# A change to a kernel

A Trainium2 kernel in Tile. Each change is traced through the code before it is run; then its result is given, and at the end why.

## The inputs

From the reference program:

~~~python
D_MODEL = 1024
BATCH = 1
SEQ = 2048
DEPTH = 1
N_ATTN_HEADS = 8
HEAD_DIM = 64
ATTN_WIDTH = N_ATTN_HEADS * HEAD_DIM
DILATED_PATTERNS = ((128, 1), (512, 4), (2048, 16))
SPAN = 128
MAX_DILATION = 16
PAD_MULT = MAX_DILATION * SPAN
LRU_WIDTH = D_MODEL // 2
N_LRU_BLOCKS = 8
LRU_BLOCK = LRU_WIDTH // N_LRU_BLOCKS
CONV_WIDTH = 4
LRU_C = 8.0
MIX_WIDTH = ATTN_WIDTH + LRU_WIDTH
IN_WIDTH = 3 * ATTN_WIDTH + 2 * LRU_WIDTH
D_FF = 4 * D_MODEL
NORM_EPS = 1e-6
kernel_name = "hybrid_dilated_attn_rglru_block"
_drawn_inputs = setup_inputs
def setup_inputs(seed: int = 0) -> dict:
    key = jax.random.key(seed)
    ks = jax.random.split(key, 20)
    f32 = jnp.float32
    def gain(k):
        return 1.0 + 0.05 * jax.random.normal(k, (DEPTH, D_MODEL), f32)
    u = jax.random.uniform(ks[10], (DEPTH, LRU_WIDTH), f32, 0.9, 0.999)
    a0 = u ** (1.0 / LRU_C)
    lru_lambda = jnp.log(a0) - jnp.log1p(-a0)
    return {
        "x": jax.random.normal(ks[0], (BATCH, SEQ, D_MODEL), f32),
        "mix_norm_pre": gain(ks[1]),
        "mix_norm_post": gain(ks[2]),
        "mlp_norm_pre": gain(ks[3]),
        "mlp_norm_post": gain(ks[4]),
        "w_in": jax.random.normal(ks[5], (DEPTH, D_MODEL, IN_WIDTH), f32) * D_MODEL ** -0.5,
        "conv_w": jax.random.normal(ks[6], (DEPTH, CONV_WIDTH, LRU_WIDTH), f32) * CONV_WIDTH ** -0.5,
        "conv_b": 0.01 * jax.random.normal(ks[7], (DEPTH, LRU_WIDTH), f32),
        "w_rgate": jax.random.normal(ks[8], (DEPTH, N_LRU_BLOCKS, LRU_BLOCK, LRU_BLOCK), f32) * LRU_BLOCK ** -0.5,
        "b_rgate": 0.01 * jax.random.normal(ks[9], (DEPTH, LRU_WIDTH), f32),
        "w_igate": jax.random.normal(ks[11], (DEPTH, N_LRU_BLOCKS, LRU_BLOCK, LRU_BLOCK), f32) * LRU_BLOCK ** -0.5,
        "b_igate": 0.01 * jax.random.normal(ks[12], (DEPTH, LRU_WIDTH), f32),
        "lru_lambda": lru_lambda,
        "w_out": jax.random.normal(ks[13], (DEPTH, MIX_WIDTH, D_MODEL), f32) * MIX_WIDTH ** -0.5,
        "w_ff_in": jax.random.normal(ks[14], (DEPTH, D_MODEL, D_FF), f32) * D_MODEL ** -0.5,
        "w_ff_out": jax.random.normal(ks[15], (DEPTH, D_FF, D_MODEL), f32) * D_FF ** -0.5,
    }
def setup_inputs(seed=0):
    import zlib
    import numpy as np
    out = dict(_drawn_inputs(seed))
    spreads = {}
    factors = {'b_rgate': 30.511, 'b_igate': 23.993}
    for name, (base, spread) in spreads.items():
        noise = np.random.default_rng([zlib.crc32(name.encode()), seed]).standard_normal(out[name].shape)
        drawn = base * np.exp(spread * noise) if base else spread * noise
        out[name] = __import__('jax').numpy.asarray(drawn.astype(out[name].dtype))
    for name, factor in factors.items():
        out[name] = (out[name] * factor).astype(out[name].dtype)
    return out
~~~

## The kernel

This version passes the check below. Parts that the changes do not touch are left out, as marked.

~~~python
import collections
import contextlib
import numpy as np
import concourse.bass as bass
import concourse.tile as tile
from concourse import mybir
F32 = mybir.dt.float32
F32R = mybir.dt.float32r
AF = mybir.ActivationFunctionType
ALU = mybir.AluOpType
PSUM = bass.MemoryType.PSUM
DRAM = bass.MemoryType.DRAM
P = 128
S = 2048
D = 1024
KT = D // P
TB = 512
NTB = S // TB
HD = 64
# ... lines 20 to 22 left out
HT = 1024
FT = DFF // P
FC = 2
NC = 4
MR = P // NC
NBH = HT // TB
NQH = HT // P
SQ2PI = 0.7978845608028654
EPS = 1e-6
NEG = -1.0e30
def f32(ap):
    return ap.bitcast(F32)
# ... lines 35 to 38 left out
def split(nc, hi, lo, src, lo_eng=None):
    return (nc.scalar.copy(out=hi, in_=src),
            (lo_eng or nc.vector).tensor_tensor(out=lo, in0=src, in1=f32(hi), op=ALU.subtract))
def rsqrt_mean(nc, pool, ss, k, name, eps, e=None):
# ... lines 43 to 56 left out
    if e is None:
        v.scalar_tensor_tensor(out=r, in0=t, scalar=1.5, in1=r0, op0=ALU.add, op1=ALU.mult)
    else:
        v.tensor_scalar(out=t, in0=t, scalar1=1.5, scalar2=None, op0=ALU.add)
        v.tensor_tensor(out=r, in0=t, in1=r0, op=ALU.mult)
    return r
def sumsq(nc, p, acc, src, name):
    junk = p.tile([P, src.shape[-1]], mybir.dt.bfloat16, tag="junk", bufs=1, name=f"junk_{name}")
    nc.scalar.activation(out=junk, in_=src, func=AF.Square, accum_out=acc)
class Project:
    def __init__(self, tc, p, pa, pl, bank, cst, scr, x, xT, g1, w_in):
        self.tc, self.nc, self.p, self.pa, self.bank, self.cst, self.scr = tc, tc.nc, p, pa, bank, cst, scr
        self.x, self.xT, self.w_in, self.pl, self.norm = x, xT, w_in, pl, {}
        self.h, self.bc, self.lo, self.due = [None] * NBH, [None] * NBH, tc.nc.gpsimd, []
        self.g1 = p.tile([P, KT], F32, tag="g1", name="g1_sb")
        self.g1_d = g1
    def load_w(self, hf, ct, lo_eng=None, px=None):
        nc, p = self.nc, px or self.p
        hi = p.tile([P, KT, P], F32R, tag="wH", bufs=4 if px else 2, name=f"wH{hf}_{ct}")
        lo = p.tile([P, KT, P], F32R, tag="wL", bufs=4 if px else 2, name=f"wL{hf}_{ct}")
        for half in range(2):
# ... lines 78 to 84 stand in the diff
        hi = p.tile([P, KT, P], F32R, tag="wH", bufs=4, name=f"wH0_{ct}")
        lo = p.tile([P, KT, P], F32R, tag="wL", bufs=4, name=f"wL0_{ct}")
        raws = [p.tile([P, KT // 2, P], F32, tag="wraw", bufs=6, name=f"wraw0_{ct}_{i}") for i in range(2)]
        jobs = list(START)
        def weights(k):
            while jobs and jobs[0][0] <= k:
                _, k0, k1 = jobs.pop(0)
                raw = raws[k0 // (KT // 2)][:, k0 % (KT // 2):k0 % (KT // 2) + k1 - k0, :]
                nc.sync.dma_start(out=raw, in_=self.w_in[ct, :, k0:k1, :])
                split(nc, hi[:, k0:k1, :], lo[:, k0:k1, :], raw)
        self.load_x(0, px, weights)
        return hi, lo
    def load_norm(self, tb, px=None):
# ... lines 98 to 101 left out
        ss = p.tile([P, 2, n], F32, tag="ss", bufs=2, name=f"ss{tb}")
        for j in range(n):
            for i in range(parts):
                if px:
                    t = px.tile([P, D], F32, tag="xn", bufs=4, name=f"xn{tb}_{j}")
                else:
                    t = self.pa.tile([P, TB], F32, tag="t512", bufs=3, name=f"xn{tb}_{j}_{i}")
                nc.sync.dma_start(out=t, in_=self.x[tb * TB + j * P:tb * TB + (j + 1) * P, i * w:(i + 1) * w])
                nc.scalar.activation(out=t, in_=t, func=AF.Square, accum_out=ss[:, i, j:j + 1])
        if parts == 2:
            nc.vector.tensor_tensor(out=ss[:, 0, :], in0=ss[:, 0, :], in1=ss[:, 1, :], op=ALU.add)
        self.norm[tb] = rsqrt_mean(nc, p, ss[:, 0, :], n, f"x{tb}", self.cst["eps"], nc.gpsimd if px else None)
# ... lines 114 to 122 stand in the diff
                raw = p.tile([P, TB], F32, tag=f"hL1_{k + SH - KT}", bufs=1, name=f"xr{tb}_{k}")
# ... lines 124 to 142 stand in the diff
        def made(j):
            dg.append((px or self.pa).tile([P, P], F32, tag="dg", bufs=2 if px else 1, name=f"dg{tb}_{j}"))
            nc.vector.tensor_scalar(out=dg[j], in0=self.cst["ident"], scalar1=r[:, j:j + 1], scalar2=None, op0=ALU.mult)
        def spread(j):
            if j == 0:
                pbc.append(self.bank("X", f"pbc{tb}"))
            nc.tensor.matmul(pbc[0][:, j * P:(j + 1) * P], self.cst["ones"], dg[j], start=True, stop=True)
            if j == TB // P - 1:
                nc.scalar.copy(out=bcast, in_=pbc[0])
        for j in range(TB // P):
            if px:
# ... lines 154 to 161 stand in the diff
        pe = self.nc.tensor
        z = self.bank(tag, f"z{hf}_{ct}_{b}")
        for k in range(KT):
            hh, hl = self.h[b][k]
            pe.matmul(z, hi[:, k, :], hh, start=(k == 0), stop=False)
            pe.matmul(z, hi[:, k, :], hl, start=False, stop=False)
            pe.matmul(z, lo[:, k, :], hh, start=False, stop=(k == KT - 1))
            yield z
    def stored(self, kind, hf, pr, b, z):
        nc, p, scr = self.nc, self.p, self.scr
        v, pe = nc.vector, nc.tensor
        n = f"{hf}_{kind}{pr}_{b}"
        cs = slice(b * TB, (b + 1) * TB)
        zn = self.pa.tile([P, TB], F32, tag="t512", bufs=3, name=f"zn{n}")
        if kind == "q":
            v.scalar_tensor_tensor(out=zn, in0=z, scalar=HD ** -0.5, in1=self.bc[b], op0=ALU.mult, op1=ALU.mult)
        else:
            v.tensor_tensor(out=zn, in0=z, in1=self.bc[b], op=ALU.mult)
# ... lines 180 to 190 stand in the diff
            for j in range(TB // P):
# ... lines 192 to 203 stand in the diff
        now = [d for d in self.due if d[0] <= 0]
        self.due = [d for d in self.due if d[0] > 0]
        for _, fn in now:
            fn()
    def stream(self, jobs, between):
        first = {"q": 0, "k": 4, "v": 8, "x": 12, "g": 16}
        jobs = [(int(t[0]), [(t[i], int(t[i + 1])) for i in range(1, len(t), 2)]) for t in jobs.split()]
        tiles = [(hf, kind, i) for hf, ts in jobs for kind, i in ts]
        loaded = {}
        def load():
            if tiles:
                hf, kind, i = tiles.pop(0)
                loaded[hf, kind, i] = self.load_w(hf, first[kind] + i)
        load()
        for hf, ts in jobs:
            for b in range(NBH):
                for kind, i in ts:
                    if b == 0:
                        load()
                    between(hf, kind, i, b)
                    for n, last in enumerate(self.product(hf, first[kind] + i, loaded[hf, kind, i], b)):
                        self.passed()
                        if n < KT - 1:
                            yield
                    if kind in "qkv":
                        self.stored(kind, hf, i, b, last)
                    elif kind == "x":
                        self.convolved(hf, i, b, last, 10)
                    else:
                        self.gated(hf, i, b, last)
                    yield
        while self.due:
            self.passed()
    def recurrent_consts(self, conv_w, conv_b, w_r, b_r, w_i, b_i, lam):
        nc, p = self.nc, self.pl
        v, s, g = nc.vector, nc.scalar, nc.gpsimd
        self.cw = p.tile([P, 4, 4], F32, tag="cw", name="cw")
        nc.gpsimd.dma_start(out=self.cw, in_=conv_w)
        vec = self.vec = {}
        for nm, a in (("cb", conv_b), ("br", b_r), ("bi", b_i), ("lam", lam)):
            vec[nm] = p.tile([P, 4], F32, tag=f"vec_{nm}", name=f"vec_{nm}")
# ... lines 245 to 252 left out
        nl, ab, e, q, q2, hs = [sp[:, i] for i in range(6)]
# ... lines 254 to 266 left out
        self.ncs = p.tile([P, 4], F32, tag="ncs", name="ncs")
        self.pcs = p.tile([P, 4], F32, tag="pcs", name="pcs")
# ... lines 269 to 272 left out
        self.xc, self.open = {}, {}
        self.tail = p.tile([P, 4, 3], F32, tag="tail", name="tail")
        v.memset(self.tail, 0.0)
        self.state = p.tile([P, 4], F32, tag="state", name="state")
        v.memset(self.state, 0.0)
    def begin(self, w, px):
# ... lines 279 to 282 left out
        def followed(c, b, wait):
            self.convolved(0, c, b, z["x", c, b], wait, px)
# ... lines 285 to 295 left out
        self.after(5, first)
        product("x", 0, 1, "P")
        product("g", 0, 1, "P")
        self.after(3, second)
# ... lines 300 to 303 left out
    def convolved(self, hf, c, b, zx, wait, px=None):
        nc, p = self.nc, px if px and c % 2 else self.pl
        v, s = nc.vector, nc.scalar
        n = f"{hf}_{c}_{b}"
# ... lines 308 to 321 stand in the diff
        v, s, pe = nc.vector, nc.scalar, nc.tensor
# ... lines 323 to 353 stand in the diff
        n = f"{hf}_{c}_{b}"
# ... lines 355 to 372 stand in the diff
    nc = tc.nc
    v, s, g, pe = nc.vector, nc.scalar, nc.gpsimd, nc.tensor
    ident = cst["ident"]
    NK = (hf + 1) * HT
    NX = 2 * (hf + 1)
# ... lines 378 to 383 left out
    def transpose_split(blocks, dst_h, dst_l, name):
# ... lines 385 to 387 left out
        split(nc, dst_h, dst_l, t[:, 0:len(blocks) * P])
# ... lines 389 to 395 left out
        tags, bufs, n = (("thA", "tlA"), 1, n) if part == "A" else (("thB", "tlB"), 2, n)
        return [p.tile([P, (8 if hf else n) * P], F32R, tag=t, bufs=bufs, name=f"{t}{hf}") for t in tags]
    def fold(dst, o, pat, **kw):
        t = p.tile([HD, TB], F32, tag="fold", bufs=1, name="fold")
        s.copy(out=t, in_=o[HD:P, :])
        v.tensor_tensor(out=dst, in0=o[0:HD, :].rearrange(pat, **kw), in1=t.rearrange(pat, **kw), op=ALU.add)
    def softmax_rows(st, u, cols, sp, sm, parts, mask, name):
        neg = p.tile([P, len(parts)], F32, tag="neg", bufs=4, name=f"neg{name}")
        for j, (c0, w) in enumerate(parts):
            v.tensor_tensor_reduce(out=sm[:, c0:c0 + w], in0=sp[:, c0:c0 + w], in1=mask[:, mask.shape[-1] - w:],
                                   scale=1.0, scalar=-3.0e38, op0=ALU.add, op1=ALU.max,
# ... lines 407 to 412 left out
        def exps(parts=list(parts)):
            for j, (c0, w) in enumerate(parts):
                s.activation(out=sm[:, c0:c0 + w], in_=sm[:, c0:c0 + w], func=AF.Exp, bias=neg[:, j:j + 1],
                             accum_out=st[:, 1, u, cols[j]:cols[j] + 1])
# ... lines 417 to 423 stand in the diff
        else:
            kh, kl = [p.tile([P, NK], F32R, tag=f"k{x}", bufs=2, name=f"k{x}{n_}") for x in "hl"]
        vb = p.tile([P, NX * NC, P], F32R, tag="vb", bufs=1 + hf, name=f"vb{n_}")
        qa = (pw or p).tile([P, HT], F32R, tag="w" if hf else "qa", bufs=WB if hf else 1, name=f"qa{n_}")
        yield qs, kh, kl, vb, qa
        nc.sync.dma_start(out=f32(qs), in_=f32(scr["q"][hf][pr][u].rearrange("a c t -> c a t")))
        def by_runs():
            for i in range(NBH):
                v.tensor_copy(out=qa[:, i * TB:(i + 1) * TB].rearrange("p (n c m) -> p n c m", c=NC, m=MR), in_=runs(qs)[:, i])
        yield
        for a, t in ((0, kh), (1, kl)):
# ... lines 435 to 446 stand in the diff
        na = pj.tile([P, HT], F32, tag="na", bufs=2, name=f"na{n_}")
        nb = pj.tile([P, HT], F32, tag="nb", bufs=1 + hf, name=f"nb{n_}")
        return st, na, nb
    def values_a(pr):
        n_ = f"{hf}_{pr}"
        va = p.tile([P, NQH + hf, 2 * P], F32R, tag="va", bufs=1, name=f"va{n_}")
        if hf:
            nc.sync.dma_start(out=f32(va[:, 0, :]), in_=f32(scr["v"][0][pr][TB:HT, :].rearrange("(c n m) d -> c m n d", c=NC, m=MR)[:, :, 3]))
        for c in range(NC):
            cs = slice(c * MR, (c + 1) * MR)
            for i in range(NBH):
                t0 = i * TB + c * P
                (g if hf else nc.sync).dma_start(out=f32(va[cs, hf + 4 * i:hf + 4 * i + 4, :]),
                                                 in_=f32(scr["v"][hf][pr][t0:t0 + P, :].rearrange("(n m) d -> m n d", m=MR)))
        return va
    def units(pr):
# ... lines 463 to 466 left out
        def head(u):
            def get(rest=True):
                pair_env()
                if u not in env:
                    env["l", u] = head_loads(pr, u)
                    env[u] = next(env["l", u])
                for _ in env["l", u]:
                    if not rest:
                        break
                else:
                    if "va" not in env:
                        env["va"] = values_a(pr)
                return env[u]
            return get
        def part_a(u, b):
# ... lines 482 to 485 left out
            def scores(b2):
# ... lines 487 to 492 left out
                for j in range(2):
# ... lines 494 to 499 left out
                    dst = sp[:, c0:c0 + w].rearrange("p (n c m) -> p n c m", c=NC, m=MR)
# ... lines 501 to 510 left out
            def turn(b2):
                if "p" not in loc:
                    loc["p"] = probs("A", 8)
                th, tl = loc["p"]
                sm, s0 = loc[b2]
                ts = slice(4 * b2 * P + s0, 4 * (b2 + 1) * P)
                transpose_split([sm[:, i:i + P] for i in range(s0, TB, P)], th[:, ts], tl[:, ts], f"{n_}_{b}_{b2}")
            def values():
                th, tl = loc["p"]
# ... lines 520 to 523 left out
                for i, (kb, c0, c1) in enumerate(keys):
                    j = c0 // (2 * P)
                    dst = o[:, j * P:j * P + c1 - c0]
                    for x in (th, tl):
# ... lines 528 to 533 stand in the diff
            n_ = f"{hf}_{2 * pr + u}"
            row = slice(u * HD, (u + 1) * HD)
            get, loc = head(u), {}
            slots = [(x, i) for x in range(NX) for i in range(2) if x <= 2 * hf + i]
# ... lines 538 to 542 left out
            def scores(i):
                qs, kh, kl, vb, qa = get()
# ... lines 545 to 555 left out
                dst = sp[:, c0:c0 + w].rearrange("p (x m) -> p x m", m=P)
# ... lines 557 to 660 left out
GB = 6
SB = 4
BANKS = {"P": 2, "X": 1, "B": 2, "T": 2, "O": 1}
RINGS = {"A": "PPX", "C": "TTO"}
class Shared:
# ... lines 666 to 668 left out
        return self.px.tile(list(shape), F32, tag="r", bufs=RB, name=name)
    def w(self, name, shape=(P, D)):
        return self.px.tile(list(shape), F32, tag="w", bufs=WB, name=name)
    def pair(self, name, shape):
        return [self.pg.tile(list(shape), F32R, tag=f"f{x}", bufs=GB, name=f"{name}{x}") for x in "HL"]
    def s(self, name, shape, dt=F32):
# ... lines 675 to 681 stand in the diff
        wo[k] = [p.tile([P, D], F32R, tag=f"wo{x}{k}", name=f"wo{x}{hf}_{k}") for x in "HL"]
    for k in order:
        hi, lo = wo[k]
        between()
        with tc.issue_after(cst["load"].ins) if hf else contextlib.nullcontext():
# ... lines 687 to 693 stand in the diff
        self.nc, self.st = nc, p.tile([P, 7], F32, tag="nm", bufs=bufs, name=f"nm_{name}")
        self.first, self.second = self.st[:, 0:1], self.st[:, 1:2]
    def half(self):
        e, st = self.nc.vector, self.st
        e.tensor_scalar(out=st[:, 2:3], in0=self.first, scalar1=1.0 / D, scalar2=EPS, op0=ALU.mult, op1=ALU.add)
        e.tensor_scalar(out=st[:, 3:4], in0=st[:, 2:3], scalar1=-0.5, scalar2=None, op0=ALU.mult)
    def full(self):
        v, st = self.nc.vector, self.st
        ss, c, h, r = self.second, st[:, 4:5], st[:, 5:6], st[:, 6:7]
        self.root = self.nc.scalar.activation(out=c, in_=ss, func=AF.Sqrt, scale=1.0 / D, bias=st[:, 2:3])
        v.tensor_scalar(out=h, in0=ss, scalar1=-0.5 / D, scalar2=st[:, 3:4], op0=ALU.mult, op1=ALU.add)
        v.reciprocal(out=c, in_=c)
        v.scalar_tensor_tensor(out=h, in0=c, scalar=h, in1=c, op0=ALU.mult, op1=ALU.mult)
        v.scalar_tensor_tensor(out=r, in0=h, scalar=1.5, in1=c, op0=ALU.add, op1=ALU.mult)
        return r
def mix_columns(nc, sh, scr, hf, order, t):
    mx = {}
    for g0 in range(0, KT, 4):
        n = f"{hf}_{t}_{g0}"
        hi, lo = sh.pair(f"m{n}", (P, 4, P))
        k0 = order[g0]
# ... lines 715 to 721 left out
        self.nc, self.sh, self.p, self.scr, self.hf, self.wo, self.order, self.x = tc.nc, sh, p, scr, hf, wo, order, x
        self.ahead = self.load(0)
        self.gb = []
        for n, src in (("2", g2), ("3", g3)):
# ... lines 726 to 729 left out
        pe, order = self.nc.tensor, self.order
        o = self.sh.bank("AC"[i], f"m{self.hf}_{t}_{i}")
        ds = slice(i * TB, (i + 1) * TB)
# ... lines 733 to 738 left out
    def load(self, t):
        tt = self.hf * NQH + t
        xt = self.sh.w(f"xt{tt}")
        self.nc.sync.dma_start(out=xt, in_=self.x[tt * P:(tt + 1) * P, :])
        return xt
# ... lines 744 to 748 left out
        half = [slice(i * TB, (i + 1) * TB) for i in range(2)]
# ... lines 750 to 752 left out
        x2 = sh.w(f"x2_{tt}")
# ... lines 754 to 758 left out
        for i, ds in enumerate(half):
# ... lines 760 to 767 left out
        for i, ds in enumerate(half):
# ... lines 769 to 786 left out
        self.nc, self.sh, self.hf, self.H = nc, sh, hf, {}
# ... lines 788 to 793 left out
    def split(self, b, src, cs, e=None):
        return split(self.nc, self.H[b][0][:, :, cs], self.H[b][1][:, :, cs], src[:, :, cs], lo_eng=e)
# ... lines 796 to 798 left out
        th, c = divmod(t, TB // P)
        cs = slice(c * P, (c + 1) * P)
# ... lines 801 to 818 left out
    def sums(self, e, cs):
        (b11, t3), (b21, _) = self.R
        e.tensor_tensor(out=b11[:, :, cs], in0=t3[:, :, cs], in1=b11[:, :, cs], op=ALU.add)
        e.tensor_tensor(out=b21[:, :, cs], in0=b21[:, :, cs], in1=b11[:, :, cs], op=ALU.subtract)
    def late(self, b):
        (t2, _), (t4, b22) = self.R
# ... lines 825 to 841 left out
        raw = []
        f = {}
        def load(f):
            if hf and j < 2:
                return None, None
            t = place[j] if f == 0 and j < 2 else sh.w(f"w1r{n}_{f}", (P, KT, P))
            nc.sync.dma_start(out=t, in_=w1[2 * j + f])
            return t[:, 0:KH], t[:, KH:KT]
# ... lines 850 to 899 left out
        s.copy(out=z11, in_=a)
# ... lines 901 to 904 left out
        s.copy(out=z12, in_=a)
# ... lines 906 to 908 left out
        s.copy(out=z22, in_=a)
# ... lines 910 to 953 left out
    order = ORDER2[hf]
    m_at = {m: i for i, m in enumerate(order)}
    left, right = slice(0, TB), slice(TB, D)
    def factors(m, j):
        parts = load(m, j)
        for hi, lo in parts:
            split_there(nc, hi, lo)
        return [*parts[0], *parts[1]]
    def load(m, j):
        n = f"{hf}_{m}_{j}"
        at = j if hf else (m_at[m] * NJ + j) % 4
        parts = []
        for x, src in (("a", scr["a"][hf][j][:, SCR[m]]),
                       ("b", scr["w2"][j][:, plain[m]] if m in plain else scr["b"][j][:, SCR_B[m]])):
            if at < GB // 2:
                hi, lo = sh.pair(f"{x}{n}", (P, TB))
            elif at < (GB + SB // 2) // 2:
                hi, lo = [sh.s(f"{x}{n}{y}", (P, TB), F32R) for y in "HL"]
            else:
                hi, lo = [p.tile([P, TB], F32R, tag="e", bufs=4 * NJ - 2 * GB - SB, name=f"{x}{n}{y}") for y in "HL"]
            with tc.issue_after(cst["load"].ins) if "load" in cst else contextlib.nullcontext():
                cst["load"] = nc.sync.dma_start(out=f32(lo), in_=src)
            parts.append((hi, lo))
        return parts
# ... lines 978 to 984 left out
        lo, hi = y[t], y[n4 + t]
        dst = {1: lo[:, left], 2: lo[:, left], 6: hi[:, left], 4: hi[:, left], 7: hi[:, right], 5: hi[:, right],
               3: lo[:, right]}[m]
# ... lines 988 to 992 left out
        g4b.append(p.tile([P, D], F32, tag="g4b", name=f"g4b{hf}"))
# ... lines 994 to 996 left out
        x2 = sh.w(f"x2e{tt}")
# ... lines 998 to 1020 left out
        for ds in (left, right):
# ... lines 1022 to 1027 left out
        x2 = load_x2(tt)
# ... lines 1029 to 1037 left out
        for ds in (left, right):
            v.scalar_tensor_tensor(out=y[t][:, ds], in0=y[t][:, ds], scalar=r, in1=x2[:, ds], op0=ALU.mult, op1=ALU.add)
            nc.sync.dma_start(out=out[tt // NC, tt % NC][:, ds], in_=y[t][:, ds])
    g4b, banks = [], {}
    if hf == 0:
        sets = [(m, j) for m in order for j in range(NJ)]
        made, jobs = {}, []
# ... lines 1045 to 1121 left out
def interleave(units, rest, begin, gaps, pause=0):
    ends = []
# ... lines 1124 to 1133 left out
    for pr in range(NP):
        parts, ending, load = units(pr)
# ... lines 1136 to 1139 left out
    for _ in range(8):
# ... lines 1141 to 1145 left out
    for k, (_, turn, values, ending) in enumerate(todo):
# ... lines 1147 to 1183 left out
NJ = FT // 2
KH = KT // 2
ORDER2 = (1, 6, 5, 3, 2, 7, 4), (1, 2, 6, 7, 5, 4, 3)
START = ((0, 0, 2), (1, 2, 4), (3, 4, 8))
def trunk(tc, x, xT, g1, g2, g3, g4, w_in, conv_w, conv_b, w_r, b_r, w_i, b_i, lam, w_out, w1, w2,
# ... lines 1189 to 1191 left out
    def sb(name, side):
        return tc.tile_pool(name=name, bufs=1, side=side, reuse_waits="tile")
    def pp(name, side):
        return tc.tile_pool(name=name, bufs=1, side=side, space=PSUM, reuse_waits="tile")
    order = [4, 5, 6, 7, 0, 1, 2, 3]
    with (
        tc.tile_pool(name="cst", bufs=1, side="left") as c,
        tc.tile_pool(name="scr", bufs=1, space=DRAM) as d,
    ):
        cst = {}
        cst["ident"] = c.tile([P, P], F32, name="ident")
        nc.gpsimd.dma_start(out=cst["ident"], in_=ident_d)
        cst["sel"] = c.tile([P, NC + MR], F32, name="sel")
        nc.gpsimd.dma_start(out=cst["sel"], in_=sel_d)
        cst["ones"] = c.tile([P, P], F32, name="ones")
        nc.vector.memset(cst["ones"], 1.0)
        cst["eps"] = c.tile([P, 1], F32, name="eps")
# ... lines 1209 to 1213 left out
        scr = {
# ... lines 1215 to 1218 left out
            "mix": [d.tile([KT, P, HT], F32, name=f"smix{hf}") for hf in range(2)],
            "x2": [d.tile([P, D], F32, name=f"sx2{i}") for i in range(S // P)],
            "a": [[d.tile([P, 7, TB], F32, name=f"sa{hf}_{j}") for j in range(NJ)] for hf in range(2)],
            "b": [d.tile([P, 4, TB], F32, name=f"sb{j}") for j in range(NJ)],
            "w2": [d.tile([P, 3, TB], F32, name=f"sw2{j}") for j in range(NJ)],
            "f": {(j, m): d.tile([2, P, TB], F32, name=f"sf{j}_{m}") for j in AHEAD for m in AHEAD[j]},
            "wout": [d.tile([P, D], F32, name=f"swo{k}") for k in range(KT)],
        }
        per = contextlib.ExitStack()
        banks = per.enter_context(pp("banks", "left"))
        turn = collections.Counter()
        def bank(tag, name):
            if tag in RINGS:
                turn[tag] += 1
# ... lines 1233 to 1240 stand in the diff
            lst = contextlib.ExitStack()
            pl = lst.enter_context(sb("lru", "left"))
            pj = Project(tc, p1, p1a, pl, bank, cst, scr, x, xT, g1, w_in)
            pj.recurrent_consts(conv_w, conv_b, w_r, b_r, w_i, b_i, lam)
            xst = contextlib.ExitStack()
            px = xst.enter_context(sb("x0", "right"))
            w = {12: pj.load_start(12, px)}
            w[16] = pj.load_w(0, 16, nc.vector, px)
            w[13] = pj.load_w(0, 13, nc.vector, px)
            pj.load_norm(0, px)
            w[17] = pj.load_w(0, 17, nc.gpsimd, px)
            pj.load_x(1, px)
            pj.load_norm(1, px)
            with tc.manual_schedule(engines={mybir.EngineType.PE}):
                pj.begin(w, px)
            pj.load_norm(2, px)
            pj.load_norm(3, px)
            copies = [(scr["wout"][k], w_out[k]) for k in order]
            for j in range(NJ):
                copies += [(scr["w2"][j][:, 0], w2[2 * j][:, 0:TB]),
                           (scr["w2"][j][:, 1:3], w2[2 * j + 1].rearrange("p (a d) -> p a d", a=2))]
            def between(hf, kind, i, b):
                if (hf, kind, i, b) in NEWX:
# ... lines 1264 to 1291 stand in the diff
        sh.px = per.enter_context(sb("px", "left"))
        def half(hf, wo, mx):
            with contextlib.ExitStack() as st:
                F = Factors(nc, sh, hf, st.enter_context(sb(f"hA{hf}", "left")))
                h2 = {}
                po = st.enter_context(sb(f"op{hf}", "left"))
                with contextlib.nullcontext():
                    place = [po.tile([P, 4, TB], F32, name="place1")] if hf else [
                        po.tile([P, KT, P], F32, name=f"place0_{j}") for j in range(2)]
                    op = OutProj(tc, sh, po, scr, hf, wo, order, x, g2, g3)
                    def columns(t):
                        F.columns(cst["ident"], t, h2.pop(t))
                    for t in range(NQH):
# ... lines 1305 to 1313 left out
                    F.tiles(st.enter_context(sb(f"hB{hf}", "right")), F.LATE)
# ... lines 1315 to 1322 left out
                    made = F.done
                    for step in (1, "T2", 0, "T4", 1, "T1", 0, 1, "B22"):
                        with tc.issue_after(made[0].ins), tc.issue_after(made[1].ins):
                            if step in F.LATE:
                                made = F.late(step)
                            else:
                                next(pairs[step])
                                made = made if hf else sh.made
                end = mlp_in_rest(pairs)
                next(end)
            return end
        def run_all(steps):
            for _ in steps:
                pass
        with per, tc.manual_schedule(engines={mybir.EngineType.PE}):
            end = half(0, wo, ready)
            with sb("y0", "left") as p:
                rest = mlp_out(tc, sh, p, cst, scr, 0, w2, g4, out)
# ... lines 1341 to 1347 stand in the diff
                run_all(rest)
                with tc.issue_after(cst["load"].ins):
                    ready = [mix_columns(nc, sh, scr, 1, order, t) for t in range(2)]
            end = half(1, wo, ready)
            with sb("y1", "left") as p:
                rest = mlp_out(tc, sh, p, cst, scr, 1, w2, g4, out)
                next(rest)
# ... lines 1355 to 1365 stand in the diff
    run = np.arange(P).reshape(MR, NC).T.reshape(-1)
    dist = run[:, None] + P - np.concatenate([run, run + P])[None, :]
    mask_a = np.where((dist >= 0) & (dist <= P), 0.0, NEG).astype(np.float32)
    dist = np.arange(P)[:, None] + 3 * P - np.arange(4 * P)[None, :]
    mult = ((dist >= 0) & (dist <= P)) * 1 + ((dist >= 0) & (dist % 4 == 0))
# ... lines 1371 to 1373 left out
    return np.eye(P, dtype=np.float32), sel, mask_a, mask_b
def _layout(inp):
    a = {k: np.asarray(t) for k, t in inp.items()}
    col = lambda t, n: t.reshape(n, P).T
    blk = lambda t: t.reshape(4, 2, HD, HD).transpose(1, 2, 0, 3)
# ... lines 1379 to 1396 left out
    arrays, args = {}, []
# ... lines 1398 to 1406 left out
~~~

## The check

Each version is built for the chip and then run in the instruction-level simulator with its race detector on. The run must end, and the outputs must be finite and agree with the reference within bounds. A version can fail by a data race, a semaphore race, a deadlock, NaN or inf, wrong values, a read of memory that it has not written, or a refusal by the build. The simulator fills memory that was never written with NaN and refuses most reads of bytes that still belong to an earlier tile. Tile gives a tile its slot at its first write; tiles of one tag take their slots in the order in which the code first writes them, while other ready work may be reordered; a deadlock over slots is found when the kernel is built.

## Change 1, to the kernel above

~~~diff
--- before.py
+++ after.py
@@ -78,7 +78,11 @@
             k0 = half * (KT // 2)
             raw = (px or self.pa).tile([P, KT // 2, P], F32, tag="wraw", bufs=6 if px else 2, name=f"wraw{hf}_{ct}_{half}")
             nc.sync.dma_start(out=raw, in_=self.w_in[ct, :, k0:k0 + KT // 2, :])
-            split(nc, hi[:, k0:k0 + KT // 2, :], lo[:, k0:k0 + KT // 2, :], raw, lo_eng=lo_eng or self.lo)
+            args = hi[:, k0:k0 + KT // 2, :], lo[:, k0:k0 + KT // 2, :], raw, lo_eng or self.lo
+            if px:
+                split(nc, *args)
+            else:
+                self.split_later(8 + 2 * half, *args)
         return hi, lo
     def load_start(self, ct, px):
         nc, p = self.nc, px
@@ -114,9 +118,10 @@
     def load_x(self, tb, px=None, also=None):
         nc, p = self.nc, self.p
         cs = slice(tb * TB, (tb + 1) * TB)
-        row = []
+        row = self.h[tb % NBH] = []
         b = tb % NBH
-        for k in range(KT):
+        raws = {}
+        def load(k):
             if k < KT - SH:
                 raw = p.tile([P, TB], F32, tag=f"hL{b}_{k + SH}", bufs=1, name=f"xr{tb}_{k}")
             elif px and not b:
@@ -124,19 +129,30 @@
             elif px:
                 raw = px.tile([P, TB], F32, tag="xl", bufs=2, name=f"xr{tb}_{k}")
             else:
-                raw = self.pa.tile([P, TB], F32, tag="wraw", bufs=2, name=f"xr{tb}_{k}")
+                raw = self.pa.tile([P, TB], F32, tag="t512", bufs=3, name=f"xr{tb}_{k}")
             nc.sync.dma_start(out=raw, in_=self.xT[k, :, cs])
-            if tb == 0 and k == 0:
-                nc.sync.dma_start(out=self.g1, in_=self.g1_d)
+            raws[k] = raw
+        def upper(k):
             hi = p.tile([P, TB], F32R, tag="hH", bufs=2 * KT, name=f"hH{tb}_{k}")
             lo = p.tile([P, TB], F32R, tag=f"hL{b}_{k}", bufs=1, name=f"hL{tb}_{k}")
-            nc.scalar.activation(out=hi, in_=raw, func=AF.Identity, scale=self.g1[:, k:k + 1])
-            nc.vector.scalar_tensor_tensor(out=lo, in0=raw, scalar=self.g1[:, k:k + 1], in1=f32(hi),
+            nc.scalar.activation(out=hi, in_=raws[k], func=AF.Identity, scale=self.g1[:, k:k + 1])
+            row.append((hi, lo))
+        def lower(k):
+            hi, lo = row[k]
+            nc.vector.scalar_tensor_tensor(out=lo, in0=raws[k], scalar=self.g1[:, k:k + 1], in1=f32(hi),
                                            op0=ALU.mult, op1=ALU.subtract)
-            row.append((hi, lo))
-            if also:
-                also(k)
-        self.h[tb % NBH] = row
+        for k in range(KT):
+            if px:
+                load(k)
+                if tb == 0 and k == 0:
+                    nc.sync.dma_start(out=self.g1, in_=self.g1_d)
+                upper(k)
+                lower(k)
+                if also:
+                    also(k)
+            else:
+                for n, fn in ((k // 2 if k < KT - SH else 6, load), (5 + k, upper), (6 + k, lower)):
+                    self.after(n, lambda k=k, fn=fn: fn(k))
     def spread_norm(self, tb, px=None):
         nc, r, dg, pbc = self.nc, self.norm[tb], [], []
         bcast = self.p.tile([P, TB], F32, tag="bc", bufs=2, name=f"bc{tb}")
@@ -154,8 +170,8 @@
                 made(j)
                 spread(j)
             else:
-                self.after(4 + 3 * j, lambda j=j: made(j))
-                self.after(6 + 3 * j, lambda j=j: spread(j))
+                self.after(6 + j, lambda j=j: made(j))
+                self.after(7 + j, lambda j=j: spread(j))
         self.bc[tb % NBH] = bcast
     def product(self, hf, ct, w, b, tag="P"):
         hi, lo = w
@@ -180,11 +196,13 @@
         if kind != "v":
             zh = self.pa.tile([P, TB], F32R, tag="zh", bufs=1, name=f"zh{n}")
             zl = self.pa.tile([P, TB], F32R, tag="zl", bufs=1, name=f"zl{n}")
-            self.cst["pool"] = split(nc, zh, zl, zn, lo_eng=self.lo)[1]
             dst = scr[kind][hf][pr]
-            for u in range(2):
-                nc.sync.dma_start(out=f32(dst[u, 0, :, cs]), in_=f32(zh[u * HD:(u + 1) * HD, :]))
-                nc.sync.dma_start(out=f32(dst[u, 1, :, cs]), in_=f32(zl[u * HD:(u + 1) * HD, :]))
+            def store(a, t):
+                for u in range(2):
+                    nc.sync.dma_start(out=f32(dst[u, a, :, cs]), in_=f32(t[u * HD:(u + 1) * HD, :]))
+            self.split_later(1, zh, zl, zn, self.lo)
+            self.after(2, lambda: store(0, zh))
+            self.after(4, lambda: store(1, zl))
             return
         def turned():
             pt = self.bank("X", f"vt{n}")
@@ -192,12 +210,15 @@
                 pe.transpose(pt[:, j * P:(j + 1) * P], zn[:, j * P:(j + 1) * P], self.cst["ident"])
             ptv = pt.rearrange("p (n h c) -> p n h c", h=2, c=HD)
             vs = self.pa.tile([P, TB // P, 2, 2, HD], F32R, tag="vst", bufs=1, name=f"vs{n}")
-            split(nc, vs[:, :, :, 0, :], vs[:, :, :, 1, :], ptv)
-            nc.sync.dma_start(out=f32(scr["v"][hf][pr][cs, :].rearrange("(n p) c -> p n c", p=P)),
-                              in_=f32(vs.rearrange("p n u a c -> p n (u a c)")))
+            self.split_later(1, vs[:, :, :, 0, :], vs[:, :, :, 1, :], ptv)
+            self.after(4, lambda: nc.sync.dma_start(out=f32(scr["v"][hf][pr][cs, :].rearrange("(n p) c -> p n c", p=P)),
+                                                    in_=f32(vs.rearrange("p n u a c -> p n (u a c)"))))
         self.after(4, turned)
     def after(self, n, fn):
         self.due.append([n, fn])
+    def split_later(self, n, hi, lo, src, lo_eng=None):
+        self.after(n, lambda: self.nc.scalar.copy(out=hi, in_=src))
+        self.after(n + 1, lambda: (lo_eng or self.nc.vector).tensor_tensor(out=lo, in0=src, in1=f32(hi), op=ALU.subtract))
     def passed(self):
         for d in self.due:
             d[0] -= 1
@@ -308,14 +329,22 @@
         xr = p.tile([P, TB + 3], F32, tag="xr", bufs=1, name=f"xr{n}")
         s.copy(out=xr[:, 0:3], in_=self.tail[:, c, :])
         v.tensor_tensor(out=in_time(xr[:, 3:TB + 3]), in0=by_residue(zx), in1=by_residue(self.bc[b]), op=ALU.mult)
-        s.copy(out=self.tail[:, c, :], in_=xr[:, TB:TB + 3])
         xc = p.tile([P, TB], F32, tag="xc", bufs=2 if p is self.pl else 1, name=f"xc{n}")
-        s.activation(out=xc, in_=xr[:, 3:TB + 3], func=AF.Identity, scale=self.cw[:, c, 3:4],
-                     bias=self.vec["cb"][:, c:c + 1])
-        for t in (2, 1, 0):
-            v.scalar_tensor_tensor(out=xc, in0=xr[:, t:t + TB], scalar=self.cw[:, c, t:t + 1], in1=xc,
-                                   op0=ALU.mult, op1=ALU.add)
         self.xc[c, b], self.open[hf, c, b] = xc, None
+        def taps():
+            s.copy(out=self.tail[:, c, :], in_=xr[:, TB:TB + 3])
+            s.activation(out=xc, in_=xr[:, 3:TB + 3], func=AF.Identity, scale=self.cw[:, c, 3:4],
+                         bias=self.vec["cb"][:, c:c + 1])
+        def sums():
+            for t in (2, 1, 0):
+                v.scalar_tensor_tensor(out=xc, in0=xr[:, t:t + TB], scalar=self.cw[:, c, t:t + 1], in1=xc,
+                                       op0=ALU.mult, op1=ALU.add)
+        if px:
+            taps()
+            sums()
+        else:
+            self.after(1, taps)
+            self.after(3, sums)
         self.after(wait, lambda: self.opened(hf, c, b, p, px))
     def opened(self, hf, c, b, p, px):
         nc, vec, xc = self.nc, self.vec, self.xc[c, b]
@@ -323,31 +352,36 @@
         n = f"{hf}_{c}_{b}"
         pr = self.bank("X", f"pr{n}")
         pe.matmul(pr, self.bd["r"][:, c, :], xc, start=True, stop=True)
-        r = p.tile([P, TB], F32, tag="lr", bufs=1, name=f"r{n}")
-        s.activation(out=r, in_=pr, func=AF.Tanh, scale=0.5, bias=vec["br"][:, c:c + 1])
-        def rest():
+        r, i, th, a2 = [p.tile([P, TB], F32, tag=t, bufs=1, name=f"{t}{n}") for t in ("lr", "li", "lt", "la")]
+        def gate_r():
+            s.activation(out=r, in_=pr, func=AF.Tanh, scale=0.5, bias=vec["br"][:, c:c + 1])
+        def gate_i():
             pi = self.bank("O" if px else "X", f"pi{n}")
             pe.matmul(pi, self.bd["i"][:, c, :], xc, start=True, stop=True)
-            i = p.tile([P, TB], F32, tag="li", bufs=1, name=f"i{n}")
-            s.activation(out=i, in_=pi, func=AF.Tanh, scale=0.5, bias=vec["bi"][:, c:c + 1])
-            th = p.tile([P, TB], F32, tag="lt", bufs=1, name=f"th{n}")
-            s.activation(out=th, in_=r, func=AF.Tanh, scale=self.pcs[:, c:c + 1], bias=self.pcs[:, c:c + 1])
-            s.activation(out=r, in_=r, func=AF.Exp, scale=self.ncs[:, c:c + 1], bias=self.ncs[:, c:c + 1])
-            a2 = p.tile([P, TB], F32, tag="la", bufs=1, name=f"a2{n}")
-            s.activation(out=a2, in_=r, func=AF.Square)
+            acts = [
+                lambda: s.activation(out=i, in_=pi, func=AF.Tanh, scale=0.5, bias=vec["bi"][:, c:c + 1]),
+                lambda: s.activation(out=th, in_=r, func=AF.Tanh, scale=self.pcs[:, c:c + 1], bias=self.pcs[:, c:c + 1]),
+                lambda: s.activation(out=r, in_=r, func=AF.Exp, scale=self.ncs[:, c:c + 1], bias=self.ncs[:, c:c + 1]),
+                lambda: s.activation(out=a2, in_=r, func=AF.Square)]
+            for fn in acts[1:] + acts[:1] if not px else acts:
+                fn()
+        def weight():
             v.scalar_tensor_tensor(out=th, in0=a2, scalar=1.0, in1=th, op0=ALU.add, op1=ALU.mult)
+            v.scalar_tensor_tensor(out=i, in0=i, scalar=1.0, in1=xc, op0=ALU.add, op1=ALU.mult)
+        def root():
             s.activation(out=th, in_=th, func=AF.Sqrt, scale=0.25)
-            v.scalar_tensor_tensor(out=i, in0=i, scalar=1.0, in1=xc, op0=ALU.add, op1=ALU.mult)
+        def state():
             v.tensor_tensor(out=i, in0=i, in1=th, op=ALU.mult)
             v.tensor_tensor_scan(out=xc, data0=r, data1=i, initial=self.state[:, c:c + 1], op0=ALU.mult, op1=ALU.add)
             v.tensor_copy(out=self.state[:, c:c + 1], in_=xc[:, TB - 1:TB])
             ends = self.open.pop((hf, c, b))
             if ends:
                 ends()
-        if px:
-            rest()
-        else:
-            self.after(4, rest)
+        for wait, fn in ((0, gate_r), (2, gate_i), (4, weight), (5, root), (7, state)):
+            if px:
+                fn()
+            else:
+                self.after(wait, fn)
     def gated(self, hf, c, b, zg, px=None):
         nc, p, xc = self.nc, px if px and c % 2 else self.pl, self.xc[c, b]
         v, s = nc.vector, nc.scalar
@@ -355,18 +389,24 @@
         gr = p.tile([P, TB], F32, tag="gr", bufs=1, name=f"gr{n}")
         v.tensor_tensor(out=gr, in0=zg, in1=self.bc[b], op=ALU.mult)
         ge = p.tile([P, TB], F32, tag="ge", bufs=1, name=f"ge{n}")
-        s.activation(out=ge, in_=gr, func=AF.Square)
-        v.scalar_tensor_tensor(out=ge, in0=ge, scalar=1.0 / 0.044715, in1=gr, op0=ALU.add, op1=ALU.mult)
-        s.activation(out=ge, in_=ge, func=AF.Tanh, scale=SQ2PI * 0.044715)
-        v.scalar_tensor_tensor(out=ge, in0=ge, scalar=1.0, in1=gr, op0=ALU.add, op1=ALU.mult)
+        steps = [
+            lambda: s.activation(out=ge, in_=gr, func=AF.Square),
+            lambda: v.scalar_tensor_tensor(out=ge, in0=ge, scalar=1.0 / 0.044715, in1=gr, op0=ALU.add, op1=ALU.mult),
+            lambda: s.activation(out=ge, in_=ge, func=AF.Tanh, scale=SQ2PI * 0.044715),
+            lambda: v.scalar_tensor_tensor(out=ge, in0=ge, scalar=1.0, in1=gr, op0=ALU.add, op1=ALU.mult)]
+        for wait, fn in zip((1, 2, 3, 5), steps):
+            if px:
+                fn()
+            else:
+                self.after(wait, fn)
         def ends():
             v.scalar_tensor_tensor(out=by_residue(ge), in0=by_residue(ge), scalar=0.5, in1=in_time(xc), op0=ALU.mult,
                                    op1=ALU.mult)
             nc.gpsimd.dma_start(out=scr_cols(self.scr["mix"][hf][4 + c], b), in_=ge)
-        if (hf, c, b) in self.open:
+        if (hf, c, b) in self.open and px:
             self.open[hf, c, b] = ends
         else:
-            self.after(5, ends)
+            self.after(6, ends)
 def scr_cols(t, b):
     return t[:, b * TB:(b + 1) * TB]
 def attention(tc, p, bank, cst, scr, hf, mask_a_d, mask_b_d, pj, pw=None, px=None):
@@ -417,7 +457,6 @@
         return exps
     def head_loads(pr, u):
         n_ = f"{hf}_{2 * pr + u}"
-        ud = slice(u * P, (u + 1) * P)
         qs = pw.tile([P, HT], F32R, tag="w", bufs=WB, name=f"qs{n_}") if hf else p.tile([P, HT], F32R, tag="qs", bufs=2, name=f"qs{n_}")
         if px:
             kh, kl = [px.tile([P, NK], F32R, tag="r", bufs=4, name=f"k{x}{n_}") for x in "hl"]
@@ -435,12 +474,15 @@
             for x in range(hf + 1):
                 nc.sync.dma_start(out=f32(t[:, x * HT:(x + 1) * HT]), in_=f32(twice(scr["k"][x][pr][u, a])))
                 yield
-        for x in range(hf + 1):
-            if x:
-                yield
-            nc.sync.dma_start(out=f32(vb[:, x * NQH:(x + 1) * NQH, :]),
-                              in_=f32(scr["v"][x][pr].rearrange("(g p) d -> p g d", p=P)[:, :, ud]))
+        for x in range(hf):
+            load_vb(pr, u, x, vb)
+            yield
+        if hf:
+            load_vb(pr, u, 1, vb)
         by_runs()
+    def load_vb(pr, u, x, vb):
+        nc.sync.dma_start(out=f32(vb[:, x * NQH:(x + 1) * NQH, :]),
+                          in_=f32(scr["v"][x][pr].rearrange("(g p) d -> p g d", p=P)[:, :, u * P:(u + 1) * P]))
     def pair_loads(pr):
         n_ = f"{hf}_{pr}"
         st = {k: pj.tile([P, 2, 2, NQH], F32, tag=f"st{k}", bufs=2, name=f"st{k}{n_}") for k in "AB"}
@@ -528,6 +570,8 @@
                         pe.matmul(dst, env["va"][:, kb + hf, ud], x[:, c0:c1], start=(i == 0 and x is th),
                                   stop=(i == len(keys) - 1 and x is tl))
                 fold(runs(env["na"])[row, b], o, "p (n c m) -> p n c m", c=NC, m=MR)
+                if hf == 0 and b == 0:
+                    load_vb(pr, u, 0, get()[3])
             return [lambda i=i: scores(i) for i in range(2)], [lambda i=i: turn(i) for i in range(2)], values
         held = {}
         def part_b(u, c):
@@ -675,7 +719,7 @@
         return self.pg.tile(list(shape), dt, tag="s", bufs=SB, name=name)
 def split_there(nc, hi, lo, lo_eng=None):
     split(nc, hi, lo, f32(lo), lo_eng)
-def load_w_out(tc, p, w_out, hf, order, cst, between):
+def load_w_out(tc, p, w_out, hf, order, cst, between, later=None):
     nc = tc.nc
     wo = {}
     for k in reversed(order):
@@ -687,7 +731,10 @@
             nc.sync.dma_start(out=f32(lo), in_=w_out[k])
         for i in range(2):
             ds = slice(i * TB, (i + 1) * TB)
-            split_there(nc, hi[:, ds], lo[:, ds])
+            if later:
+                later(8 + 3 * i, hi[:, ds], lo[:, ds], f32(lo[:, ds]))
+            else:
+                split_there(nc, hi[:, ds], lo[:, ds])
     return wo
 class Norm:
     def __init__(self, nc, p, name, bufs=4):
@@ -1233,8 +1280,8 @@
                 tag = RINGS[tag][turn[tag] % 3 - 1]
             return banks.tile([P, TB], F32, tag=tag, bufs=BANKS[tag], name=name)
         wst = contextlib.ExitStack()
-        def load_wo(hf, between=lambda: None):
-            return load_w_out(tc, wst.enter_context(sb(f"wo{hf}", "right")), scr["wout"], hf, order, cst, between)
+        def load_wo(hf, between, later=None):
+            return load_w_out(tc, wst.enter_context(sb(f"wo{hf}", "right")), scr["wout"], hf, order, cst, between, later)
         with contextlib.ExitStack() as st:
             p1a = st.enter_context(sb("p1a", "left"))
             p1 = st.enter_context(sb("p1", "left"))
@@ -1264,28 +1311,26 @@
                     n = NEWX[hf, kind, i, b]
                     pj.load_x(n)
                     pj.spread_norm(n)
-                if "pool" not in cst:
-                    return
-                with tc.issue_after(cst["pool"].ins):
-                    for dst, src in copies[:1 if len(copies) > 2 * NJ else 2]:
-                        nc.gpsimd.dma_start(out=dst, in_=src)
-                del copies[:1 if len(copies) > 2 * NJ else 2]
+                if copies and (hf or kind == "q" and i > 0 or "pool" in cst):
+                    cst["pool"] = True
+                    nc.gpsimd.dma_start(out=copies[0][0], in_=copies[0][1])
+                    del copies[0]
             place = {"S": ("B", "B"), "pT": ("T", "T"), "o": ("O", "T")}
-            with tc.manual_schedule(engines={mybir.EngineType.PE}):
+            with tc.manual_schedule(engines=ORDERED):
                 steps = pj.stream(JOBS, between)
-                for _ in range(8 * AHEADJOBS):
-                    next(steps)
+                def run(n):
+                    for _ in range(n):
+                        next(steps, None)
+                run(8 * AHEADJOBS)
                 xst.close()
                 with sb("at0", "right") as pa:
                     interleave(attention(tc, pa, lambda k, n: bank(place[k][0], n), cst, scr, 0, mask_a, mask_b, pa), steps,
                                16, (1, 1, 1, 3, 4, 3), 10)
-                for _ in range(REST):
-                    next(steps)
                 pg = per.enter_context(sb("g2", "right"))
                 sh = Shared(pg, bank)
                 lst.close()
-                wo = load_wo(0)
                 pj.lo = nc.vector
+                wo = load_wo(0, lambda: run(12), pj.split_later)
                 for _ in steps:
                     pass
             ready = [mix_columns(nc, sh, scr, 0, order, t) for t in range(2)]
@@ -1341,7 +1386,7 @@
                 next(rest)
                 run_all(end)
                 with sb("at1", "right") as pa:
-                    with tc.manual_schedule(engines={mybir.EngineType.Activation, mybir.EngineType.DVE, mybir.EngineType.SP}):
+                    with tc.manual_schedule(engines=ORDERED - {mybir.EngineType.PE}):
                         interleave(attention(tc, pa, lambda k, n: bank(place[k][1], n), cst, scr, 1, mask_a, mask_b, p,
                                              sh.px, sh.px), rest, FIRSTFILL, (2, 2, 2, 2, 1, 1))
                 wo = load_wo(1, lambda: [next(rest, None) for _ in range(4)])
@@ -1355,11 +1400,11 @@
                 run_all(end)
                 run_all(rest)
 SH = 2
-JOBS = ("0q0 0k0 0v0 0x2 0g2 0q1 0k1 0v1 0q2 0k2 0v2 0x3 0q3 0g3 0k3v3 1x0q0 1g0 1k0 1x1 1v0 1g1 1x2 1g2 1x3 1g3 "
+JOBS = ("0q0 0k0 0v0 0x2 0g2 0q1 0k1 0v1 0q2 0k2 0v2 0x3 0q3 0g3 0k3 0v3 1x0 1q0 1g0 1k0 1x1 1v0 1g1 1x2 1g2 1x3 1g3 "
         "1q1 1k1 1v1 1q2 1k2 1v2 1q3 1k3 1v3")
-NEWX = {(0, "k", 3, 1): 2, (1, "x", 0, 0): 3}
+NEWX = {(0, "v", 3, 1): 2, (1, "x", 0, 0): 3}
 AHEADJOBS = 10
-REST = 0
+ORDERED = {getattr(mybir.EngineType, e) for e in ("PE", "Activation", "DVE", "SP")}
 def _by_residue(t):
     return t.reshape(NTB, P, NC, -1).transpose(0, 2, 1, 3).reshape(t.shape)
 def _constants():
~~~

### Trace

1. Hunks in order.
- `load_w`: without `px`, the weight split moves to `split_later(8 + 2 * half, ...)`. It touches tags `wH`, `wL` (2 slots) and `wraw` (2 slots).
- `load_x`: becomes `load`, `upper`, `lower`, deferred without `px`. It touches `hL{b}_{k}`, `hH`, and `t512` instead of `wraw`.
- `spread_norm`: delays become `6 + j` and `7 + j`, on `dg` and bank X.
- `stored`: q/k split and stores are deferred over `zh`, `zl`; the v split and store are deferred over `vst` and bank X.
- `split_later` is new: copy at n, subtraction at n + 1.
- `convolved`, `opened`, `gated`: split into deferred steps on `xr`, `xc`, `lr`, `li`, `lt`, `la`, `gr`, `ge`.
- `head_loads`, `load_vb`, `part_a`: for hf 0 the `vb` load moves after a fold.
- `load_w_out`, `load_wo`: optional deferred split.
- The main block: `copies` issue, `ORDERED` engines, `run`, the `JOBS` text, the `NEWX` key; `REST` is gone.

2. The deferral clock. `passed` lowers every entry by 1 and runs those at 0 or less. Entries made inside a pass first fall on the next pass, so waits 0 and 1 are equal. `stream` calls `self.passed()` once per item of `product`, and `product` yields once per k, so one product is 8 passes. The matmuls of k are issued before that k's pass.

3. `load_x` for tb 2, called by `between(0,"v",3,1)` at pass count T. Loads of k 0..3 run at T+1, k 4 and 5 at T+2, and k 6 and 7 at T+6. Then `upper(k)` runs at T+5+k and `lower(k)` at T+6+k. The next job is `1x0`, b 0, whose matmul of k is issued at T+8+k. Is `row[k]` present and are both halves written? For k 0 these are T+5 and T+6 against T+8; for k 7, T+12 and T+13 against T+15. Both come first. Raw k sits in `hL0_{k+2}`, which `lower(k+2)` overwrites at T+8+k, after `lower(k)` at T+6+k. Old `h[0]` was last read by `0v3` b 0, before T. The ring holds.

4. `t512`, 3 slots, in that window. zn of v3 b 0 is written at T and read by `turned` at T+4. xr6 and xr7 arrive at T+6 and are finished by T+13. zn of v3 b 1 at T+8 takes the first slot, free after T+4. The tb 3 raws at T+14 take the other two. No cycle.

5. Bank X has one buffer. Does anything come between the first and last `pbc` matmul? `turned` of v3 b 0 is at T+4 with its reads at T+5 and T+6; `pbc` runs T+7 to T+10; `turned` of b 1 is at T+12, its last read by T+14; `pbc` of tb 3 runs T+15 to T+18. They are disjoint. In the pass shared by `spread(0)` and `made(1)`, list order puts spread first, and `dg` has one slot.

6. `convolved` at T: `taps` T+1, `sums` T+3, `opened` T+10, then gates at T+11 and T+12, `weight` T+14, `root` T+15, `state` T+17. For `0x2 0g2`, `gated` b 0 is at T+16 and `ends` at T+22, after `state`. For b 1 `state` is at T+25 and `ends` at T+30. `xc` has two slots; in `1g1 1x2` the new `taps` come after the old `ends` of the same b. Ordered.

7. `load_w`. In `stream` the order is:
`load()` / `for hf, ts in jobs:` / `if b == 0: load()` / `between(...)` / `for n, last in enumerate(self.product(...))`.
A middle trip first: tile n + 1 is loaded when tile n's b 0 starts. Its splits fall 8, 9, 10 and 11 passes later, and its own product starts 16 passes later. The split is finished in time. The old tile in that `wH` slot, n - 1, had its matmuls issued already. This trip closes.

8. The first trip. Is tile 0, (0, "q", 0), also given 16 passes? `load()` before the loop calls `self.load_w(0, 0)` with no `px`, so the new branch is taken: `self.split_later(8 + 2 * half, *args)`. The next statements are the b 0 `load()` for (0, "k", 0), `between`, and then `product` of tile 0. No `passed()` lies between the load and the product. The first matmul is `pe.matmul(z, hi[:, k, :], hh, ...)` with k 0, at zero passes.

9. Counting on from there: matmuls of k 0..7 are issued at passes 0..7. The copy into `hi[:, 0:4, :]` is issued in pass 8, `lo[:, 0:4, :]` in pass 9, the second half in passes 10 and 11. So all 24 matmuls of q0 b 0 name `wH0_0` and `wL0_0` before any instruction has written them. For b 1, k 0 is issued after pass 8: `hi` is written but `lo[:, 0, :]` still waits for pass 9, so its third matmul also precedes its write.

10. Could something else write those bytes first? Tile 0's `hi` and `lo` are fresh `p.tile` objects, named `wH0_0` and `wL0_0`, from `self.p`. The weights made before the stream, `w[12]`, `w[16]`, `w[13]`, `w[17]`, are in `px`, a different pool, under other names. The `begin` passes precede the first `next(steps)`, and the splits are queued only by that `next`. The printed `stream` is complete, and no hunk changes it. The removed line split at once, which is what made the first load valid.

11. Could dependency tracking repair the order? Dependencies follow the order of tracing: the matmul reads first, and the later copy is a write after a read. A tile receives its slot at its first write, and here a read precedes it. The possible outcomes are a refusal as a read of something unwritten, or a slot failure in the scheduler. The underlying fault is the read of memory without a writer.

12. The rest, briefly. `load_w_out` defers at 8 and 11, and the stream's drain `while self.due` runs before `half(0, wo, ready)`. That is in time. `load_vb` for hf 0 is called after the b 0 fold; whether part B's first read follows lies in lines left out. The DMA reading `scr["v"]` is issued after the store in code only if the gaps allow it, also partly unseen. `next(steps, None)` tolerates an exhausted stream.

13. Weighing. The step 9 fault needs no particular schedule: it occurs in the first product of the stream, ahead of everything in step 12. The forecast is a failure as a read of never-written weight tiles; a slot deadlock at build is a less likely label for the same fault.

Verdict before the run: it reads memory that it has not written, or goes out of bounds (chance of passing: 5 in 100).

### Result

The version deadlocked.

~~~text
DeadlockException: Deadlock detected!
Tile pi1_1_1_4421 (needed by I-4422, InstMatmult from kernel.py::360) is waiting for a slot of tag 'X' of pool 'banks' (bufs=1); all of that tag's slots are held by vt1_v0_0_4415.
If the tiles on a line above must be live at the same time, raise bufs= for their tag or give some of them another tag.
  line 1448, in kernel: with tile.TileContext(nc, schedule_with_timeline_sim=True) as tc:
~~~

## Trying a fix

The message says `pi1_1_1`, written by the matmul of `gate_i`, waits for the one slot of tag X, held by `vt1_v0_0`. Let 1x1 b 1 end at pass T. `opened` runs at T+10 and `gate_i`, queued there with 2, at T+12. 1v0 b 0 ends at T+8, so `turned` also runs at T+12, and first, being queued earlier. The copy out of `vt` falls at T+13, behind the activation reading `pi` on the ordered Activation queue. Each waits for the other. The new waits in `opened` and `turned` set this off. `pi` must be finished by T+11: a wait of 1 puts it behind `gate_r` there, whereas a later `turned` would meet `pbc`. Separately, step 8's fault stands: the first weight tile needs its split before `product`.

~~~diff
--- before.py
+++ after.py
@@ -71,5 +71,5 @@
         self.g1 = p.tile([P, KT], F32, tag="g1", name="g1_sb")
         self.g1_d = g1
-    def load_w(self, hf, ct, lo_eng=None, px=None):
+    def load_w(self, hf, ct, lo_eng=None, px=None, now=False):
         nc, p = self.nc, px or self.p
         hi = p.tile([P, KT, P], F32R, tag="wH", bufs=4 if px else 2, name=f"wH{hf}_{ct}")
@@ -80,5 +80,5 @@
             nc.sync.dma_start(out=raw, in_=self.w_in[ct, :, k0:k0 + KT // 2, :])
             args = hi[:, k0:k0 + KT // 2, :], lo[:, k0:k0 + KT // 2, :], raw, lo_eng or self.lo
-            if px:
+            if px or now:
                 split(nc, *args)
             else:
@@ -235,5 +235,5 @@
             if tiles:
                 hf, kind, i = tiles.pop(0)
-                loaded[hf, kind, i] = self.load_w(hf, first[kind] + i)
+                loaded[hf, kind, i] = self.load_w(hf, first[kind] + i, now=not loaded)
         load()
         for hf, ts in jobs:
@@ -378,5 +378,5 @@
             if ends:
                 ends()
-        for wait, fn in ((0, gate_r), (2, gate_i), (4, weight), (5, root), (7, state)):
+        for wait, fn in ((0, gate_r), (1, gate_i), (4, weight), (5, root), (7, state)):
             if px:
                 fn()
~~~

At T+11 `gate_r` reads `pr`, then `pi` is written and read, so X is free before `turned` at T+12. Counted over `JOBS`, only 1x1 followed by 1v0 had this meeting, and both `pbc` windows stay clear. The first tile is split at once, as before the change; all others stay deferred. No slot or space is added. The risk is a later ordering fault in left-out attention lines that the deadlock hid, such as the moved `vb` load. Chance of passing: 77 in 100.

The patched version passed the check.

The run confirms the two mends together; neither was tested alone, and the patched version was not run on a chip. The patch cures the cycle. It gives up the pass between `gate_r` and `gate_i` and the deferred split of the first weight tile. "`pi` must be finished by T+11" is too strong: with `weight` and its followers moved too, `pi` could instead come after `vt`'s last reader. The forecast's fear about the `vb` load did not show in this check.

## Why change 1 failed

With one slot and a fixed engine order, no reader of a tile may stand in an engine's queue behind an instruction that needs the next tile of that slot. That follows from `"X": 1` and `ORDERED`. Putting a tile's last reader in the code before the next tile's first write is enough to avoid this. Before the change, each user issued its writes and reads in one pass, except `pbc`, so `vt` and `pi` could not interleave.

For the weights, the writer has to precede the reader in the code; the old `load_w` split at once.

On a chip. The build stops while the instructions are being ordered, so no program exists and nothing reaches a chip.

The trace in hindsight. Steps 5 and 6 stopped short. Step 5 set `vt`'s interval only against `pbc` around `0v3`; its "They are disjoint" holds there but was not carried to the other users of bank X. Step 6 named the gates' passes and closed on `xc` and `ends`; it never asked which bank `gate_i` takes. `self.bank("O" if px else "X", f"pi{n}")`, `self.after(4, turned)`, the pair `1x1 1v0` and `"X": 1` would have shown the meeting.

The fault of steps 8 to 11 follows from the code, but the message does not report it, and what it would have led to was not run alone. Step 13 was wrong to expect it as the outcome. The patched version does not have it: `now=not loaded` splits the first tile at once.

To carry over. When steps are deferred on a shared pass counter and several of them take slots of one tag under a fixed engine order, tabulate for every group of jobs whose deferred steps can overlap the pass in which each user first writes its slot and the pass of its last reader, with queue order deciding ties. Where more tiles are open at once than the tag has slots, check that no reader which must free a slot stands behind an instruction that needs the waiting tile.
